# A change to a kernel

A Trainium2 kernel in raw Bass. Each change is traced through the code before it is run; then its result is given, and at the end why.

## The inputs

From the reference program:

~~~python
D_MODEL = 1024
BATCH = 1
SEQ = 256
DEPTH = 2
GRID_W = 64
CTX_LEN = 256
A_WIDTH = D_MODEL // 4
A_GROUPS = 4
A_GDIM = A_WIDTH // A_GROUPS
CHUNK = 128
B_HEAD_DIM = 64
B_HEADS = (D_MODEL // 2) // B_HEAD_DIM
B_KV_HEADS = B_HEADS // 4
B_WIDTH = B_HEADS * B_HEAD_DIM
WINDOW = 128
BLOCK = 128
C_V_DIM = 64
C_QK_DIM = C_V_DIM // 2
C_HEADS = (D_MODEL // 4) // C_V_DIM
C_WIDTH = C_HEADS * C_V_DIM
Q_BLOCK = 128
MIX_WIDTH = A_WIDTH + B_WIDTH + C_WIDTH
PROJ_SIZES = (2 * A_WIDTH, B_WIDTH, B_KV_HEADS * B_HEAD_DIM, B_KV_HEADS * B_HEAD_DIM,
              C_HEADS * 2 * C_QK_DIM, C_HEADS * 2 * C_QK_DIM, C_WIDTH)
PROJ_WIDTH = sum(PROJ_SIZES)
D_FF = 256 * ((8 * D_MODEL // 3 + 255) // 256)
CONV_W = 3
ROPE_BASE = 10000.0
EPS = 1e-6
N_MIXERS = 2
N_HEADS = 8
KV_HEADS = 2
GROUP = N_HEADS // KV_HEADS
HEAD_DIM = D_MODEL // N_HEADS
Q_DIM = N_HEADS * HEAD_DIM
KV_DIM = KV_HEADS * HEAD_DIM
AXIS_DIM = HEAD_DIM // 2
AXIS_PAIRS = AXIS_DIM // 2
D_FF_2 = 2816
def setup_inputs(seed=0):
    out = dict(first_inputs(seed))
    for name, value in second_inputs(seed + 1).items():
        if name != "x":
            out[name + "_2"] = value
    return out
def setup_inputs(seed=0):
    import zlib
    import numpy as np
    out = dict(_drawn_inputs(seed))
    spreads = {}
    factors = {'b_ada': 3.798,
     'norm1_g': 8.0,
     'norm2_g': 8.0,
     'a_bs': 8.0,
     'b_qnorm': 8.0,
     'b_knorm': 8.0,
     'b_sink': 8.0,
     'c_qnorm': 8.0,
     'c_knorm': 8.0,
     'c_lam': 8.0,
     'c_subln': 56.928,
     'conv_b': 8.0,
     'g_pre_mix_2': 3.428,
     'g_post_mix_2': 21.528,
     'g_post_ffn_2': 23.712,
     'g_q_2': 21.843,
     'g_k_2': 23.475,
     'b_pool_2': 64.0,
     'pool_scale_2': 29.264,
     'conv_b_2': 28.447,
     'b_mod_2': 3.312,
     'g_pre_ffn_2': 7.162}
    for name, (base, spread) in spreads.items():
        noise = np.random.default_rng([zlib.crc32(name.encode()), seed]).standard_normal(out[name].shape)
        drawn = base * np.exp(spread * noise) if base else spread * noise
        out[name] = __import__('jax').numpy.asarray(drawn.astype(out[name].dtype))
    for name, factor in factors.items():
        out[name] = (out[name] * factor).astype(out[name].dtype)
    return out
~~~

## The kernel

This version passes the check below. Parts that the changes do not touch are left out, as marked.

~~~python
import math
from contextlib import ExitStack
import numpy as np
import concourse.bass as bass
from concourse import mybir
F32, F32R, BF16 = mybir.dt.float32, mybir.dt.float32r, mybir.dt.bfloat16
ALU = mybir.AluOpType
ACT = mybir.ActivationFunctionType
AX = mybir.AxisListType
P = 128
D = 1024
KT = D // P
SEQ = 256
D_FF = 2816
FT = D_FF // P
EPS = 1e-6
NLAYER = 4
IS_L = [True, True, False, False]
TN = [512, 512, 512, 256]
TT = [512, 256, 256, 256]
# ... lines 21 to 24 left out
NUP = 2 * FT
DOWN_KT = [6, 5, 6, 5]
# ... lines 27 to 32 left out
TPROJ = [16, 16, 12, 8]
LAYER_TILES = [TPROJ[l] + NOUT[l] + NUP + KT for l in range(NLAYER)]
TBASE = [sum(LAYER_TILES[:l]) for l in range(NLAYER + 1)]
TOUT0 = [TBASE[l] + TPROJ[l] for l in range(NLAYER)]
TUP0 = [TOUT0[l] + NOUT[l] for l in range(NLAYER)]
TDOWN0 = [TUP0[l] + NUP for l in range(NLAYER)]
# ... lines 39 to 43 left out
ROUNDS = [(0, "n1"), (0, "n2"), (1, "n1"), (1, "n2"), (2, "n1"), (2, "p1"), (2, "n2"), (2, "p2"),
          (3, "n1"), (3, "p1"), (3, "n2"), (3, "p2")]
ROUND = {k: i for i, k in enumerate(ROUNDS)}
# ... lines 47 to 61 left out
LT = {"c64": 0, "s64": 256, "c32": 512, "s32": 768, "perm64": 1024, "perm32": 1152, "mask0": 1280, "mask1": 1408}
# ... lines 63 to 74 left out
def stat_cols(l):
# ... lines 76 to 78 left out
    for n in names:
        kind, nh, nt, _ = qk_kind(l, n)
# ... lines 81 to 85 left out
def build(nc, A):
    ctx = ExitStack()
    with ctx:
        origin = (nc.sbuf_base + 31) // 32 * 32
        top = [origin]
        def sb(name, shape, dt=F32, at=None):
            size = 4
            for s in shape[1:]:
                size *= s
            if dt == BF16:
                size //= 2
            if at is None:
                at = top[0]
                top[0] += (size + 31) // 32 * 32
            return nc.alloc_sbuf_tensor_at(name, shape, dt, offset=at)
        X = sb("X", [P, KT, 512])
        HH = sb("HH", [P, KT, 512], F32R)
        HL = sb("HL", [P, KT, 512], F32R)
# ... lines 104 to 109 left out
        SQ = sb("SQ", [P, 2, 512], at=yat)
        NT = sb("NT", [P, 2, 512], at=yat + 4096)
        VEC = sb("VEC", [P, NVEC])
        CST = sb("CST", [P, NCST])
        MOD = sb("MOD", [P, 192, 2])
# ... lines 115 to 120 stand in the diff
        SK = sb("SK", [P, 2, 8])
        w0 = top[0]
        assert w0 + 90112 <= nc.sbuf_usable_end, (w0, nc.sbuf_usable_end)
        MIDH = {t: sb(f"MIDH{t}", [P, FT, t], F32R, at=w0) for t in (256, 512)}
        MIDL = {t: sb(f"MIDL{t}", [P, FT, t], F32R, at=w0 + FT * t * 4) for t in (256, 512)}
        MW = sb("MW", [P, 4, 8, 512], at=w0)
        LP = sb("LP", [P, 2, 4, 32], at=w0 + 65536)
# ... lines 128 to 132 left out
        VB = sb("VB", [P, 4, P], at=w0 + 51200)
        VC = sb("VC", [P, 4, 256], at=w0 + 53248)
        AU = sb("AU", [P, 2, 512], at=w0 + 57344)
        AV = sb("AV", [P, 4, 256], at=w0 + 61440)
        OT = sb("OT", [P, 4, 768], at=w0 + 65536)
        TAB = sb("TAB", [P, 1536], at=w0 + 77824)
# ... lines 139 to 147 left out
        YB = sb("YB", [P, KT, 256], at=w0 + 57344)
# ... lines 149 to 152 left out
        banks = [ctx.enter_context(nc.psum_tensor(f"B{i}", [P, 512], F32)) for i in range(8)]
        GB, MODP, STAT, RB = banks[4], banks[5], banks[6], banks[7]
        def sem(name):
            return ctx.enter_context(nc.semaphore(name))
        vec_in, cst_in, x_in, ctx2_in, lam_in = sem("vec_in"), sem("cst_in"), sem("x_in"), sem("ctx2_in"), sem("lam_in")
        tab_in = [sem(f"tab_in{l}") for l in range(NLAYER)]
        raw_ready = [sem(f"raw_ready{s}") for s in range(4)]
        hi_done, lo_done, blk_used, drained = sem("hi_done"), sem("lo_done"), sem("blk_used"), sem("drained")
        mw_ready = [sem(f"mw_ready{c}") for c in range(4)]
# ... lines 162 to 166 left out
        sq_ready, stat_mm, rs_ready, rr_ready, rb_ready = (sem("sq_ready"), sem("stat_mm"), sem("rs_ready"),
                                                           sem("rr_ready"), sem("rb_ready"))
        nt_ready, nh_ready, nl_ready, resid = sem("nt_ready"), sem("nh_ready"), sem("nl_ready"), sem("resid")
        affine, tap0, silu_done, prod, mid_hi, mid_lo = (sem("affine"), sem("tap0"), sem("silu_done"), sem("prod"),
# ... lines 171 to 186 left out
        def cst(name, k=0, n=1):
            return CST[:, CCOL[name] + k:CCOL[name] + k + n]
        ident = CST[:, CCOL["ident"]:CCOL["ident"] + P]
        epsc = cst("eps")
        def mod(l, part, kt, cond=0):
            return MOD[:, 48 * l + 8 * part + kt, cond:cond + 1]
        segs = {512: 2, 256: 1}
        def affine_base(l):
# ... lines 195 to 202 stand in the diff
            for l in range(NLAYER):
                if n < BASE[l + 1]:
                    if n >= DOWN0[l]:
                        return DOWN_KT[(n - DOWN0[l]) % 4]
# ... lines 207 to 215 left out
        def token_major(l, name):
            return name[:2] in ("bv", "cv", "av") if IS_L[l] else name[0] == "v"
# ... lines 218 to 252 left out
        SBANK = [banks[0], banks[1], banks[4]]
        OBANK = [banks[6], banks[7]]
        mt_base = [0, 8, 12]
        def mix_groups(l):
            if IS_L[l]:
# ... lines 258 to 263 stand in the diff
            sp.dma_start(CST[:], A["cst"]).then_inc(cst_in, 16)
# ... lines 265 to 273 stand in the diff
                if not (isinstance(n4, int) and n4 == 0):
                    sp.wait_ge(lo_done, 4 * n4 - 3 + s)
                sp.dma_start(RAW[s][:, 0:kts, :].rearrange("p a b -> p (a b)"), src).then_inc(raw_ready[s], 16)
            for l in range(NLAYER):
# ... lines 278 to 285 stand in the diff
                    with sp.Fori(0, 2, 1) as i:
                        for s in range(4):
                            load(OUT0[l] // 4 + i, s, A["wout"][bass.ds((8 * l + 4 * i + s) * P, P), :], 8)
                else:
                    for s in range(4):
                        load(BASE[l] // 4, s, A["wpool"][P * s:P * s + P, :], 4)
                with sp.Fori(0, NUP // 4, 1) as i:
                    for s in range(4):
                        load(UP0[l] // 4 + i, s, A["wup"][bass.ds((NUP * l + 4 * i + s) * P, P), :], 8)
                with sp.Fori(0, KT, 1) as m:
                    for s in range(4):
                        k0 = sum(DOWN_KT[:s])
                        load(DOWN0[l] // 4 + m, s,
                             A["wdn"][bass.ds((KT * l + m) * P, P), k0 * P:(k0 + DOWN_KT[s]) * P], DOWN_KT[s])
            for kt in range(KT):
                sp.wait_ge(resid, 8 * 3 + kt + 1)
                sp.dma_start(A["out"][:, 256 * kt:256 * kt + 256], X[:, kt, 0:256]).then_inc(stored, 16)
            sp.wait_ge(stored, 16 * KT)
        @block.gpsimd
        def _(gp):
            gp.dma_start(LP[:].rearrange("p a b c -> p (a b c)"), A["lam"]).then_inc(lam_in, 16)
            def unit(g2, s, row):
                if not (isinstance(g2, int) and g2 == 0):
                    gp.wait_ge(gw_used, 2 * g2 - 1 + s)
                gp.dma_start(GW[s][:].rearrange("p a b -> p (a b)"), A["wmod1"][bass.ds(row, P), :]
                             if not isinstance(row, int) else A["wmod1"][row:row + P, :]).then_inc(gw_ready[s], 16)
            def tables(l):
                if l:
                    gp.wait_ge(blk_used, BASE[l])
                if IS_L[l]:
                    gp.dma_start(TAB[:], A["tab_l"]).then_inc(tab_in[l], 16)
                    gp.dma_start(WST[:].rearrange("p a b -> p (a b)"), A["ws"][P * l:P * l + P, :]).then_inc(
                        tab_in[l], 16)
                    gp.dma_start(BS[:].rearrange("p a b -> p (a b)"), A["bs"][P * l:P * l + P, :]).then_inc(
                        tab_in[l], 16)
                elif l == 2:
                    gp.wait_ge(nl_ready, 8 * ROUND[1, "n1"] + 8)
                    gp.dma_start(X[:, :, 256:512], A["ctx2"].rearrange("p (k t) -> p k t", k=KT)).then_inc(ctx2_in, 16)
                    gp.dma_start(TAB[:, 0:640], A["tab_s"]).then_inc(tab_in[l], 16)
                else:
                    gp.dma_start(CNT[:].rearrange("p a b -> p (a b)"), A["cnt"]).then_inc(tab_in[l], 16)
            def spread(l):
                names = qk_names[l]
                col, _, _ = scols[l]
                gp.wait_ge(qrr, l + 1)
                for q, name in enumerate(names):
                    _, nh, nt, _ = qk_kind(l, name)
                    c = 120 + col[name]
                    k = total([9, 9, 10], l) + q
                    if q >= 2:
                        gp.wait_ge(qrb, k - 1)
# ... lines 337 to 354 left out
        def _(act):
            act_f = nc.scalar.activation
            def hi_split(n4, s, kts):
                act.wait_ge(raw_ready[s], 16 * n4 + 16)
                if not (isinstance(n4, int) and n4 == 0):
                    act.wait_ge(blk_used, 4 * n4 - 3 + s)
                act_f(WH[s][:, 0:kts, :], RAW[s][:, 0:kts, :], ACT.Copy).then_inc(hi_done, 1)
# ... lines 362 to 364 left out
            def row_out(c):
# ... lines 366 to 371 left out
                act_f(ROW[:], GB[:], ACT.Copy).then_inc(gb_ev, 1)
            def squares(key, kt):
                l, which = key
                r = ROUND[key]
                t = TN[l] if which == "n1" else TT[l]
                if r == 0:
# ... lines 378 to 395 stand in the diff
                act_f(SQ[:, kt % 2, 0:t], src, ACT.Square).then_inc(sq_ready, 1)
            def roots(key):
                l, which = key
                r = ROUND[key]
                nt = (TN[l] if which == "n1" else TT[l]) // P
                act.wait_ge(stat_mm, 8 * r + 8)
                if r:
                    act.wait_ge(rr_ready, r)
                act_f(RS[:, 0:nt], STAT[:, 0:nt], ACT.Sqrt, scale=1.0 / D, bias=epsc).then_inc(rs_ready, 1)
            def norm_hi(key):
                l, which = key
                t = TN[l] if which == "n1" else TT[l]
                part = 0 if which == "n1" else 3
                base = norm_count[ROUND[key]]
                for kt in range(KT):
                    act.wait_ge(nt_ready, base + kt + 1)
                    for s in range(segs[t]):
                        out = HG[:, kt, :] if key == (3, "n1") else HH[:, kt, 256 * s:256 * s + 256]
                        ins = act_f(out, NT[:, kt % 2, 256 * s:256 * s + 256],
# ... lines 415 to 425 stand in the diff
                qi = 0
                nq = total([9, 9, 10], l)
                dst = {"bv": (VB, 0), "cv0": (VC, 0), "cv1": (VC, 1), "av0": (AV, 0), "av1": (AV, 1),
                       "v0": (SV, 0), "v1": (SV, 1)}
                for b, name in enumerate(names):
                    n = BASE[l] + b
                    bank = banks[b % 4]
                    t = proj_tokens(l, name)
                    act.wait_ge(blk_used, n + 1)
                    if name in qk_names[l]:
# ... lines 436 to 439 left out
                        act_f(SQ[:, qi % 2, 0:t], bank[:, 0:t], ACT.Square).then_inc(qsq, 1)
                        act_f(out, bank[:, 0:t], ACT.Copy).then_inc(drained, 1)
# ... lines 442 to 453 left out
                if IS_L[l]:
# ... lines 455 to 459 left out
                    for k in range(3):
                        src = ident if k == 0 else TAB[:, LT[f"mask{k - 1}"]:LT[f"mask{k - 1}"] + P]
# ... lines 462 to 468 left out
            def attention(l):
                its = ITEMS[l]
                ub, ib, gbs = total(NUNIT, l), total(NITEM, l), total(NGROUP, l)
                def exps(it):
                    for m in range(len(it["maps"])):
# ... lines 474 to 476 left out
                        if u >= 4:
                            first = next(j for j in its if j["u"] <= u - 4 < j["u"] + len(j["maps"]))
# ... lines 479 to 497 left out
                if IS_L[l]:
                    nq = TT[l] // P
                    act.wait_ge(c_sq, total([4, 2], l) + nq)
                    act_f(SM[:, 544:544 + 4 * nq], SM[:, 528:528 + 4 * nq], ACT.Sqrt, scale=1.0 / 64,
                          bias=epsc).then_inc(c_rs, 1)
                for j, (qt, c, n, m) in enumerate(mix_groups(l)):
                    act.wait_ge(mt_mm, mt_base[l] + j + 1)
                    out = HH[:, m:m + n, P * qt:P * qt + P]
                    src = banks[2 + j % 2][:, 0:n * P].rearrange("p (a b) -> p a b", b=P)
                    if IS_L[l] and c == 512:
                        ins = act_f(out, src, ACT.Copy, scale=LAM[:, l, 3:4])
                    else:
                        ins = act_f(out, src, ACT.Copy)
                    ins.then_inc(m_hi, 1)
# ... lines 512 to 521 stand in the diff
                t = TT[l]
                def body(i, last):
                    for j in range(2):
                        s0 = 2 * j
                        pair = 2 * i + j
                        pg = pairs_base(l) + pair
                        n4 = UP0[l] // 4 + i
                        yg, yv = Y[:, 2 * j, 0:t], Y[:, 2 * j + 1, 0:t]
                        g_w = (lambda k: VEC[:, bass.ds(VCOL[l, "cw"] + (NUP if IS_L[l] else FT) * k + pair, 1)]) \
                            if not isinstance(i, int) else (lambda k: vec(l, "cw", (NUP if IS_L[l] else FT) * k + pair))
                        cbg = vec(l, "cb", pair) if isinstance(i, int) else VEC[:, bass.ds(VCOL[l, "cb"] + pair, 1)]
                        act.wait_ge(mid_lo, pg + 1)
                        act.wait_ge(blk_used, 4 * n4 + s0 + 1)
                        act_f(yg, banks[s0][:, 0:t], ACT.Identity, scale=g_w(1), bias=cbg).then_inc(affine, 1)
                        split(n4, s0, last)
                        act.wait_ge(drained, TUP0[l] + 4 * i + s0 + 1)
                        act_f(yg, yg, ACT.Silu).then_inc(silu_done, 1)
                        act.wait_ge(blk_used, 4 * n4 + s0 + 2)
                        if IS_L[l]:
                            v_w = vec(l, "cw", NUP + FT + pair) if isinstance(i, int) else \
                                VEC[:, bass.ds(VCOL[l, "cw"] + NUP + FT + pair, 1)]
                            cbv = vec(l, "cb", FT + pair) if isinstance(i, int) else \
                                VEC[:, bass.ds(VCOL[l, "cb"] + FT + pair, 1)]
                            act_f(yv, banks[s0 + 1][:, 0:t], ACT.Identity, scale=v_w, bias=cbv).then_inc(affine, 1)
                        split(n4, s0 + 1, last)
                        if IS_L[l]:
                            act.wait_ge(prod, pg + 1)
                        else:
                            act.wait_ge(drained, TUP0[l] + 4 * i + s0 + 2)
                        mid = MIDH[t][:, pair, :] if isinstance(i, int) else MIDH[t][:, bass.ds(pair, 1), :]
                        act_f(mid, yv if isinstance(i, int) else Y[:, 2 * j + 1:2 * j + 2, 0:t], ACT.Copy).then_inc(
                            mid_hi, 1)
                        if l == 0:
# ... lines 555 to 568 stand in the diff
                                    banks[a][:, 0:256].unsqueeze(1)
                                act_f(yb, src, ACT.Copy).then_inc(drained, 1)
                            if last and a == 1:
                                ahead(DOWN0[l] + 4 * (2 * i + a) + s)
                            else:
                                hi_split(n4 + 1, s, DOWN_KT[s])
                            if l == 0:
# ... lines 576 to 591 stand in the diff
                if l < 3:
                    proj(l)
                    attention(l)
                    w_out(l)
                else:
                    for kt in range(KT):
                        act.wait_ge(pooled, kt // 2 + 1)
                        act_f(HH[:, kt, 0:256], HG[:, kt, :], ACT.Copy).then_inc(pool_hi, 1)
# ... lines 600 to 609 left out
        def _(dve):
# ... lines 611 to 616 left out
            def lo_split(n4, s, kts):
                dve.wait_ge(hi_done, 4 * n4 + s + 1)
                v.tensor_tensor(WL[s][:, 0:kts, :], RAW[s][:, 0:kts, :], WH[s][:, 0:kts, :].bitcast(F32),
                                ALU.subtract).then_inc(lo_done, 1)
# ... lines 621 to 634 left out
            def roots(r, nt):
                dve.wait_ge(rs_ready, r + 1)
                v.reciprocal(RR[:, 0:nt], RS[:, 0:nt]).then_inc(rr_ready, 1)
                dve.wait_ge(rb_ready, r + 1)
            def norm(key):
# ... lines 640 to 646 stand in the diff
                    for kt in range(KT):
                        if kt >= 2:
                            dve.wait_ge(resid, base + kt - 1)
                        v.scalar_tensor_tensor(out=NT[:, kt % 2, 0:256], in0=YB[:, kt, :],
# ... lines 651 to 657 left out
                base = norm_count[r]
                def lo(kt):
                    dve.wait_ge(nh_ready, base + kt + 1)
# ... lines 661 to 683 left out
            def proj(l):
# ... lines 685 to 696 left out
                ntq = TT[l] // P
                if IS_L[l]:
                    dve.wait_ge(drained, TBASE[l] + 14)
                    v.tensor_tensor(AVS[:, 0:ntq, :], AV[:, 0:ntq, :], AV[:, 0:ntq, :], ALU.mult).then_inc(av_sq, 1)
                    dve.wait_ge(av_sq, 2 * l + 1)
# ... lines 702 to 709 stand in the diff
                v.reciprocal(SM[:, 120:120 + end], SM[:, 0:end]).then_inc(qrr, 1)
                if IS_L[l]:
                    v.tensor_tensor(AV[:, 0:ntq, :].rearrange("p a (g c) -> p (a g) c", c=64),
                                    AV[:, 0:ntq, :].rearrange("p a (g c) -> p (a g) c", c=64),
                                    SM[:, 224:224 + 4 * ntq].unsqueeze(2).broadcast_to((P, 4 * ntq, 64)),
# ... lines 715 to 718 left out
                def rope(q):
                    name = names[q]
                    kind, nh, nt, gain = qk_kind(l, name)
# ... lines 722 to 735 left out
                for q, name in enumerate(names):
                    kind, nh, nt, gain = qk_kind(l, name)
# ... lines 738 to 745 left out
                if IS_L[l]:
                    for b in range(2):
# ... lines 748 to 750 left out
                        bank = banks[4] if b == 0 else banks[7]
# ... lines 752 to 758 left out
            def attention(l):
# ... lines 760 to 792 left out
                def group(it):
                    g, qt, kind = it["grp"], it["qt"], it["kind"]
                    bank = OBANK[g % 2]
# ... lines 796 to 840 left out
                for j, (qt, c, n, m) in enumerate(mix_groups(l)):
# ... lines 842 to 844 left out
                    src = banks[2 + j % 2][:, 0:n * P].rearrange("p (a b) -> p a b", b=P)
# ... lines 846 to 868 left out
            def w_up(l):
# ... lines 870 to 873 left out
                def body(i, last):
                    for j in range(2):
# ... lines 876 to 906 left out
                        if isinstance(i, int):
                            v.tensor_tensor(MIDL[t][:, pair, :], yv, MIDH[t][:, pair, :].bitcast(F32),
                                            ALU.subtract).then_inc(mid_lo, 1)
                        else:
                            v.tensor_tensor(MIDL[t][:, bass.ds(pair, 1), :], Y[:, 2 * j + 1:2 * j + 2, 0:t],
                                            MIDH[t][:, bass.ds(pair, 1), :].bitcast(F32),
                                            ALU.subtract).then_inc(mid_lo, 1)
                loop(dve, FT // 2, body)
            def w_down(l):
                def body(i, last):
                    for a in range(2):
                        for s in range(4):
                            n4 = DOWN0[l] // 4 + 2 * i + a
                            if s == 3 and IS_L[l]:
                                dve.wait_ge(blk_used, 4 * n4 + s + 1)
                                residual(l, 5, 2 * i + a, banks[a])
                            if last and a == 1:
# ... lines 924 to 937 stand in the diff
                    k0 = 2 * g
                    if h == 0:
                        lo_, hi_ = 1, PADW
                        left, right = PW[a][:, k0:, 0:PADW - 1], PW[a][:, k0:, 1:PADW]
                    else:
                        lo_, hi_ = lo_ + h, hi_ - h
                        left, right = PW[a][:, k0:, lo_ - h:hi_ - h], PW[a][:, k0:, lo_ + h:hi_ + h]
# ... lines 945 to 947 left out
                    v.tensor_tensor(HG[:, k0:k0 + 2, :], s, HG[:, k0:k0 + 2, :], ALU.subtract).then_inc(pooled, 1)
                for kt in range(KT):
                    dve.wait_ge(pool_hi, kt + 1)
                    v.tensor_tensor(HL[:, kt, 0:256], HG[:, kt, :], HH[:, kt, 0:256].bitcast(F32),
                                    ALU.subtract).then_inc(nl_ready, 1)
                for o in range(KT):
                    dve.wait_ge(blk_used, BASE[3] + o // 2 + 1)
                    v.tensor_scalar(YB[:, o, :], banks[o % 4][:, 0:256], vec(3, "bpool", o), vec(3, "pscale", o),
                                    ALU.add, ALU.mult).then_inc(drained, 1)
                    if o % 2:
                        ahead(BASE[3] + o // 2)
            v.memset(CV[:, 4 * KT:], 0.0).then_inc(cv_ready, 1)
# ... lines 960 to 967 stand in the diff
            for l in range(2):
                v.tensor_reduce(LAM[:, l, 0:2], LPM[:, l], AX.X, ALU.add).then_inc(lam_dots, 1)
            for l in range(2):
                dve.wait_ge(lam_exp, l + 1)
                link(v.tensor_tensor(LAM[:, l, 2:3], LAM[:, l, 1:2], LAM[:, l, 0:1], ALU.subtract))
                link(v.tensor_scalar(LAM[:, l, 2:3], LAM[:, l, 2:3], -LAM_INIT[l], None, ALU.add))
                v.tensor_scalar(SK[:, l, :], vec(l, "sink", 0, 8), 1.0 / SCALE["b"], None, ALU.mult)
# ... lines 975 to 980 stand in the diff
            dve.wait_ge(mod_add, 1)
            derive(0, 0)
            for l in range(NLAYER):
# ... lines 984 to 986 left out
                norm((l, "n1"))
# ... lines 988 to 992 left out
                    pool(l)
                if not IS_L[l]:
# ... lines 995 to 1002 stand in the diff
                    v.tensor_tensor(MOD[:, 48:192, :].rearrange("p a b -> p (a b)"),
                                    MOD[:, 48:192, :].rearrange("p a b -> p (a b)"), MODP[:, 96:384],
                                    ALU.add).then_inc(mod_add, 1)
                    dve.wait_ge(mod_add, 3)
                if not IS_L[l]:
                    norm((l, "p2"))
# ... lines 1009 to 1016 stand in the diff
                    mm(bank[:, 0:t], wh, b, start=False, stop=False)
                    ins = mm(bank[:, 0:t], wl, a, start=False, stop=stop and k == kts - 1)
                return ins
            def products_tok(s, bank, t):
                for q in range(t // P):
                    cols = slice(P * q, P * q + P)
                    for k in range(8):
                        mm(bank[:, cols], HH[:, k, cols], WH[s][:, k, :], start=k == 0, stop=False)
                        mm(bank[:, cols], HH[:, k, cols], WL[s][:, k, :], start=False, stop=False)
                        ins = mm(bank[:, cols], HL[:, k, cols], WH[s][:, k, :], start=False, stop=k == 7)
                return ins
            def unit(c, u, W, ready, count):
                pe.wait_ge(ready, count)
# ... lines 1030 to 1040 left out
            def col_sums(c, col, second):
                pe.wait_ge(gb_ev, c + 1)
                sel = cst("sel", 2 * second, 2)
                for j in range(4):
                    out = MODP[:, col + 2 * j:col + 2 * j + 2] if isinstance(col, int) else \
# ... lines 1046 to 1061 stand in the diff
                ins.then_inc(rb_ready, 1)
            def proj(l):
                names = proj_names[l]
                base = norm_count[ROUND[l, "n1"]]
# ... lines 1066 to 1068 left out
                def sums(name):
                    q = qi[0]
                    kind, nh, nt, _ = qk_kind(l, name)
                    pe.wait_ge(qsq, nq + q + 1)
                    w = {"b": cst("blk64", 0, 2), "c": cst("blk32", 0, 4), "s": cst("ones")}[kind]
                    for t in range(nt):
                        c = col[name] + nh * t
                        ins = mm(STAT[:, c:c + nh], SQ[:, q % 2, P * t:P * t + P], w, start=True, stop=True)
                    ins.then_inc(qstat, 1)
                    qi[0] += 1
                for b, name in enumerate(names):
                    n = BASE[l] + b
# ... lines 1081 to 1091 stand in the diff
                    if l == 0:
                        if b % 2 == 0 and b:
                            col_sums(3 + b // 2, 8 * (3 + b // 2), 0)
# ... lines 1095 to 1102 left out
                pe.wait_ge(drained, TBASE[l] + TPROJ[l])
# ... lines 1104 to 1111 left out
                for q, name in enumerate(qk_names[l]):
                    nt = qk_kind(l, name)[2]
# ... lines 1114 to 1122 left out
                if IS_L[l]:
                    pe.wait_ge(vn_ready, l + 1)
                    for b in range(2):
                        bank = banks[4] if b == 0 else banks[7]
# ... lines 1127 to 1132 left out
            def attention(l):
# ... lines 1134 to 1142 left out
                def scores(it):
                    a, b = it["keys"]
                    qt = it["qt"]
                    for m, (q, k) in enumerate(it["maps"]):
# ... lines 1147 to 1149 left out
                        bank = SBANK[u % 3]
# ... lines 1151 to 1192 left out
                if IS_L[l]:
                    pe.wait_ge(ot_ready, total([4, 2], l) + TT[l] // P)
                for j, (qt, c, n, m) in enumerate(mix_groups(l)):
                    if j >= 2:
                        pe.wait_ge(m_lo, mlo_base(l) + j - 1)
                    for k in range(n):
                        ins = nc.tensor.transpose(banks[2 + j % 2][:, P * k:P * k + P],
                                                  out[:, qt, c + P * k:c + P * k + P], ident)
                    ins.then_inc(mt_mm, 1)
            def mlo_base(l):
                return [2, 12, 16][l]
# ... lines 1204 to 1221 stand in the diff
                    n4 = UP0[l] // 4 + i
# ... lines 1223 to 1229 stand in the diff
                                col_sums(c - 1, 192 + 8 * i, 1)
# ... lines 1231 to 1237 stand in the diff
            def w_down(l):
                t = TT[l]
                def body(i, last):
                    for a in range(2):
                        n4 = DOWN0[l] // 4 + 2 * i + a
# ... lines 1243 to 1250 stand in the diff
                                if b in (2, 4, 6):
# ... lines 1252 to 1266 stand in the diff
                    norm_sums((l, "n1"))
                if l < 3:
                    proj(l)
                    attention(l)
                    w_out(l)
                else:
                    base = norm_count[ROUND[3, "n1"]]
                    for b in range(4):
                        pe.wait_ge(lo_done, BASE[3] + b + 1)
                        pe.wait_ge(nl_ready, base + 2 * b + 2)
                        for e in range(2):
                            o = 2 * b + e
                            if o >= 4:
                                pe.wait_ge(drained, TBASE[3] + o - 3)
                            ins = products(b, 2, banks[o % 4], 256, k0=2 * b, w0=2 * e)
                        ins.then_inc(blk_used, 1)
# ... lines 1283 to 1316 left out
def _blocks(w, kts=KT):
# ... lines 1318 to 1406 left out
~~~

## The check

Each version is built for the chip and then run in the instruction-level simulator with its race detector on. The run must end, and the outputs must be finite and agree with the reference within bounds. A version can fail by a data race, a semaphore race, a deadlock, NaN or inf, wrong values, a read of memory that it has not written, or a refusal by the build. The simulator fills memory that was never written with NaN and refuses most reads of bytes that still belong to an earlier tile.

## Change 1, to the kernel above

~~~diff
--- before.py
+++ after.py
@@ -115,6 +115,7 @@
         CV = sb("CV", [P, 4 * KT + 28])
         ROW = sb("ROW", [P, 512])
         DER = sb("DER", [P, 4, KT, 2])
+        WARM = sb("WARM", [P, 16])
         RS = sb("RS", [P, 4])
         RR = sb("RR", [P, 4])
         LAM = sb("LAM", [P, 2, 4])
@@ -195,8 +196,10 @@
             return sum((2 if IS_L[m] else 1) * FT for m in range(l))
         def pairs_base(l):
             return FT * l
-        def loop(eng, n, body):
-            with eng.Fori(0, n - 1, 1) as i:
+        def loop(eng, n, body, peel=False):
+            if peel:
+                body(0, False)
+            with eng.Fori(1 if peel else 0, n - 1, 1) as i:
                 body(i, False)
             body(n - 1, True)
         def block_kts(n):
@@ -258,6 +261,10 @@
                 return [(qt, c, n, m) for qt in range(TT[l] // P) for c, n, m in ((0, 4, 2), (512, 2, 6))]
             return [(qt, c, 4, c // P) for qt in range(2) for c in (0, 512)]
         norm_count = [8 * sum(w[0] == "n" for _, w in ROUNDS[:r]) for r in range(len(ROUNDS))]
+        LATE = [k for k in ROUNDS if k == (3, "p1") or not IS_L[k[0]] and k[1] == "n2" or k == (3, "n1")]
+        def norm_after(l, which):
+            key = {"out": (l, "n2" if IS_L[l] else "p1"), "down": (l + 1, "n1") if IS_L[l] else (l, "p2")}[which]
+            return ROUND[key], TN[key[0]] if key[1] == "n1" else TT[key[0]]
         block = ctx.enter_context(nc.Block())
         @block.sync
         def _(sp):
@@ -265,9 +272,6 @@
             sp.dma_start(VEC[:], A["vec"]).then_inc(vec_in, 16)
             sp.dma_start(MOD[:].rearrange("p a b -> p (a b)"), A["bmod"]).then_inc(vec_in, 16)
             sp.dma_start(CV[:, 0:4 * KT], A["cvec"]).then_inc(cst_in, 16)
-            for c in range(4):
-                sp.dma_start(MW[:, c].rearrange("p a b -> p (a b)"), A["wmod0"][P * c:P * c + P, :]).then_inc(
-                    mw_ready[c], 16)
             sp.dma_start(X[:, :, 0:256], A["x"].rearrange("p (k t) -> p k t", k=KT)).then_inc(x_in, 16)
             sp.dma_start(X[:, :, 256:512], A["ctx"].rearrange("p (k t) -> p k t", k=KT)).then_inc(x_in, 16)
             def load(n4, s, src, kts):
@@ -278,8 +282,12 @@
                 if l < 3:
                     base = sum(NPROJ[:l])
                     if l == 0:
-                        for s in range(4):
-                            load(0, s, A["wproj"][s * P:s * P + P, :], 8)
+                        for c in range(4):
+                            sp.dma_start(MW[:, c].rearrange("p a b -> p (a b)"), A["wmod0"][P * c:P * c + P, :]
+                                         ).then_inc(mw_ready[c], 16)
+                            if c in (1, 2):
+                                for s in (2 * c - 2, 2 * c - 1):
+                                    load(0, s, A["wproj"][s * P:s * P + P, :], 8)
                     with sp.Fori(0 if l else 1, NPROJ[l] // 4, 1) as i:
                         for s in range(4):
                             load(BASE[l] // 4 + i, s, A["wproj"][bass.ds((base + 4 * i + s) * P, P), :], 8)
@@ -378,18 +386,11 @@
                     if kt == 0:
                         act.wait_ge(x_in, 32)
                 elif which[0] == "p":
-                    first = TDOWN0[l] if which == "p2" else TOUT0[l] if l == 2 else TBASE[l]
-                    act.wait_ge(drained, first + kt + 1)
-                elif which == "n2" and IS_L[l]:
-                    act.wait_ge(drained, TOUT0[l] + kt + 1)
-                elif which == "n1" and IS_L[l - 1]:
-                    act.wait_ge(drained, TDOWN0[l - 1] + kt + 1)
+                    act.wait_ge(drained, TBASE[l] + kt + 1)
                 elif which == "n1":
                     act.wait_ge(resid, 8 * POST[l - 1, "p2"] + kt + 1)
                 else:
                     act.wait_ge(resid, 8 * POST[l, "p1"] + kt + 1)
-                if key == (2, "n1") and kt == 0:
-                    act.wait_ge(ctx2_in, 16)
                 if 8 * r + kt >= 2:
                     act.wait_ge(stat_mm, 8 * r + kt - 1)
                 src = YB[:, kt, :] if which[0] == "p" else X[:, kt, 0:t]
@@ -415,11 +416,30 @@
                                     ACT.Identity, bias=mod(l, part, kt, s))
                     ins.then_inc(nh_ready, 1)
             def norm(key):
-                for kt in range(KT):
-                    squares(key, kt)
-                roots(key)
+                if key in LATE:
+                    for kt in range(KT):
+                        squares(key, kt)
+                if key != (0, "n1"):
+                    roots(key)
                 if key[1][0] == "n":
                     norm_hi(key)
+            def warm(func):
+                act_f(WARM[:, warmed[0]:warmed[0] + 1], epsc, func)
+                warmed[0] += 1
+            def tile_squares(l, which, m, a, bank):
+                r, t = norm_after(l, which)
+                if l == 1 and which == "down" and isinstance(m, int):
+                    act.wait_ge(ctx2_in, 16)
+                act.wait_ge(stat_mm, 8 * r + m - 1)
+                if not IS_L[l]:
+                    act_f(SQ[:, a, 0:t], bank[:, 0:t], ACT.Square).then_inc(sq_ready, 1)
+                    return
+                act.wait_ge(drained, (TOUT0[l] if which == "out" else TDOWN0[l]) + m + 1)
+                if isinstance(m, int):
+                    act_f(SQ[:, a, 0:t], X[:, m, 0:t], ACT.Square).then_inc(sq_ready, 1)
+                else:
+                    act_f(SQ[:, a:a + 1, 0:t], X[:, bass.ds(m, 1), 0:t], ACT.Square).then_inc(sq_ready, 1)
+            warmed = [0]
             def proj(l):
                 names = proj_names[l]
                 col, split, end = scols[l]
@@ -512,10 +532,16 @@
             def w_out(l):
                 for m in range(NOUT[l]):
                     n = OUT0[l] + m
+                    bank = banks[(TOUT0[l] + m) % 4]
+                    if m == 6:
+                        warm(ACT.Sqrt)
                     if not IS_L[l]:
                         act.wait_ge(blk_used, n + 1)
-                        act_f(YB[:, m, :], banks[(TOUT0[l] + m) % 4][:, 0:256], ACT.Copy).then_inc(drained, 1)
+                        tile_squares(l, "out", m, m % 2, bank)
+                        act_f(YB[:, m, :], bank[:, 0:256], ACT.Copy).then_inc(drained, 1)
                     ahead(n)
+                    if IS_L[l]:
+                        tile_squares(l, "out", m, m % 2, bank)
                     if l == 0 and m in (3, 7):
                         row_out(12 + m // 4)
             def w_up(l):
@@ -555,14 +581,18 @@
                             row_out(14 + 2 * i + j)
                 def split(n4, s, last):
                     hi_split(n4 + 1, s, DOWN_KT[s] if last else 8)
+                warm(ACT.Silu)
                 loop(act, FT // 2, body)
             def w_down(l):
                 def body(i, last):
+                    if last:
+                        warm(ACT.Sqrt)
                     for a in range(2):
                         for s in range(4):
                             n4 = DOWN0[l] // 4 + 2 * i + a
                             act.wait_ge(blk_used, 4 * n4 + s + 1)
                             if s == 3 and not IS_L[l]:
+                                tile_squares(l, "down", 2 * i + a, a, banks[a])
                                 o = TDOWN0[l] + 2 * i + a
                                 yb = YB[:, 2 * i + a, :] if isinstance(i, int) else YB[:, bass.ds(2 * i + a, 1), :]
                                 src = banks[a][:, 0:256] if isinstance(i, int) else \
@@ -576,16 +606,22 @@
                                 b = 4 * a + s
                                 if b in (1, 3, 5):
                                     row_out(36 + 3 * i + b // 2)
-                loop(act, KT // 2, body)
+                            if s == 3 and IS_L[l]:
+                                tile_squares(l, "down", 2 * i + a, a, banks[a])
+                loop(act, KT // 2, body, peel=True)
             act.wait_ge(cst_in, 32)
             act.wait_ge(cv_ready, 1)
             act_f(CV[:, 0:4 * KT], CV[:, 0:4 * KT], ACT.Silu).then_inc(cv_ready, 1)
-            for s in range(4):
-                hi_split(0, s, 8)
             for l in range(2):
                 act.wait_ge(lam_dots, l + 1)
                 act_f(LAM[:, l, 0:2], LAM[:, l, 0:2], ACT.Exp).then_inc(lam_exp, 1)
+            for kt in range(KT):
+                squares((0, "n1"), kt)
+            roots((0, "n1"))
             for c in range(4):
+                if c >= 2:
+                    hi_split(0, 2 * c - 4, 8)
+                    hi_split(0, 2 * c - 3, 8)
                 row_out(c)
             for l in range(NLAYER):
                 norm((l, "n1"))
@@ -640,7 +676,8 @@
                 l, which = key
                 t = TN[l] if which == "n1" else TT[l]
                 r = ROUND[key]
-                roots(r, t // P)
+                if r:
+                    roots(r, t // P)
                 if which[0] == "p":
                     slot = 2 if which == "p1" else 3
                     base = 8 * POST[key]
@@ -702,8 +739,6 @@
                     v.tensor_reduce(SM[:, 240:240 + 4 * ntq],
                                     AVS[:, 0:ntq, :].rearrange("p a (g c) -> p (a g) c", c=64), AX.X,
                                     ALU.add).then_inc(av_sq, 1)
-                    if ntq < 4:
-                        pass
                 dve.wait_ge(qrs, l + 1)
                 if IS_L[l]:
                     link(v.reciprocal(SM[:, 224:224 + 4 * ntq], SM[:, 104:104 + 4 * ntq]))
@@ -924,14 +959,13 @@
                                 ahead(DOWN0[l] + 4 * (2 * i + a) + s)
                             else:
                                 lo_split(n4 + 1, s, DOWN_KT[s])
-                loop(dve, KT // 2, body)
+                loop(dve, KT // 2, body, peel=True)
             def pool(l):
                 nbase = norm_count[ROUND[3, "n1"]]
                 link(v.memset(PW[0][:], 0.0))
                 dve.wait_ge(nh_ready, nbase + 8)
                 link(v.tensor_copy(PW[0][:, :, 8:264], HG[:]))
                 dve.wait_ge(tab_in[3], 16)
-                src, dst, reach = 0, 1, 0
                 order = [(0, 1, 0), (1, 2, 1), (2, 0, 2), (0, 1, 4)]
                 lo_, hi_ = 0, PADW
                 for g, (a, b, h) in enumerate(order):
@@ -960,8 +994,6 @@
             for k in range(2):
                 v.memset(LAM[:, 0, k:k + 1], 0.0).then_inc(mid_lo, 1)
             dve.wait_ge(mid_lo, 2)
-            for s in range(4):
-                lo_split(0, s, 8)
             dve.wait_ge(lam_in, 16)
             dve.wait_ge(vec_in, 32)
             link(v.tensor_tensor(LPM[:], LP[:, :, 0:4:2, :], LP[:, :, 1:4:2, :], ALU.mult))
@@ -975,6 +1007,9 @@
                 v.tensor_scalar(LAM[:, l, 3:4], vec(l, "subln"), 1.0 - LAM_INIT[l], None, ALU.mult).then_inc(
                     lam_ready, 1)
             dve.wait_ge(lam_ready, 2)
+            roots(0, 4)
+            for s in range(4):
+                lo_split(0, s, 8)
             dve.wait_ge(sel_done, 4)
             v.tensor_tensor(MOD[:, 0:16, :].rearrange("p a b -> p (a b)"),
                             MOD[:, 0:16, :].rearrange("p a b -> p (a b)"), MODP[:, 0:32], ALU.add).then_inc(mod_add, 1)
@@ -995,8 +1030,6 @@
                     norm((l, "p1"))
                 norm((l, "n2"))
                 w_up(l)
-                if l == 0:
-                    pass
                 w_down(l)
                 if l == 0:
                     dve.wait_ge(sel_done, 48)
@@ -1009,8 +1042,10 @@
         @block.tensor
         def _(pe):
             mm = nc.tensor.matmul
-            def products(s, kts, bank, t, k0=0, H=HH, L=HL, first=True, stop=True, w0=0):
+            def products(s, kts, bank, t, k0=0, H=HH, L=HL, first=True, stop=True, w0=0, ready=None):
                 for k in range(kts):
+                    if ready:
+                        pe.wait_ge(ready[0], ready[1] + k + 1)
                     a, b = H[:, k0 + k, 0:t], L[:, k0 + k, 0:t]
                     wh, wl = WH[s][:, w0 + k, :], WL[s][:, w0 + k, :]
                     mm(bank[:, 0:t], wh, a, start=first and k == 0, stop=False)
@@ -1046,16 +1081,19 @@
                         MODP[:, bass.ds(col + 2 * j, 2)]
                     ins = mm(out, ROW[:, P * j:P * j + P], sel, start=True, stop=True)
                 ins.then_inc(sel_done, 1)
+            def norm_sum(r, kt, a, t, first):
+                pe.wait_ge(sq_ready, 8 * r + kt + 1)
+                for q in range(t // P):
+                    ins = mm(STAT[:, q:q + 1], SQ[:, a, P * q:P * q + P], cst("ones"), start=first and q == 0,
+                             stop=True, skip_group_check=True)
+                ins.then_inc(stat_mm, 1)
             def norm_sums(key):
                 l, which = key
                 r = ROUND[key]
                 nt = (TN[l] if which == "n1" else TT[l]) // P
-                for kt in range(KT):
-                    pe.wait_ge(sq_ready, 8 * r + kt + 1)
-                    for q in range(nt):
-                        ins = mm(STAT[:, q:q + 1], SQ[:, kt % 2, P * q:P * q + P], cst("ones"),
-                                 start=kt == 0 and q == 0, stop=kt == KT - 1, skip_group_check=True)
-                    ins.then_inc(stat_mm, 1)
+                if key in LATE or r == 0:
+                    for kt in range(KT):
+                        norm_sum(r, kt, kt % 2, P * nt, kt == 0)
                 pe.wait_ge(rr_ready, r + 1)
                 for q in range(nt):
                     ins = nc.tensor.transpose(RB[:, P * q:P * q + P], RR[:, q:q + 1].broadcast_to((P, P)), ident)
@@ -1081,11 +1119,10 @@
                     pe.wait_ge(lo_done, n + 1)
                     if TBASE[l] + b >= 4:
                         pe.wait_ge(drained, TBASE[l] + b - 3)
-                    if b == 0:
-                        pe.wait_ge(nl_ready, base + 8)
                     bank = banks[b % 4]
                     t = proj_tokens(l, name)
-                    ins = products_tok(n % 4, bank, t) if token_major(l, name) else products(n % 4, 8, bank, t)
+                    ins = products_tok(n % 4, bank, t) if token_major(l, name) else \
+                        products(n % 4, 8, bank, t, ready=(nl_ready, base) if b == 0 else None)
                     ins.then_inc(blk_used, 1)
                     if b and names[b - 1] in qk_names[l]:
                         sums(names[b - 1])
@@ -1204,18 +1241,22 @@
             def w_out(l):
                 if not NOUT[l]:
                     return
+                r, t = norm_after(l, "out")
                 pe.wait_ge(m_lo, mlo_base(l) + len(mix_groups(l)))
                 for m in range(8):
                     n = OUT0[l] + m
                     pe.wait_ge(lo_done, n + 1)
                     pe.wait_ge(drained, TOUT0[l] + m - 3)
                     products(n % 4, 8, banks[(TOUT0[l] + m) % 4], TT[l]).then_inc(blk_used, 1)
+                    if m:
+                        norm_sum(r, m - 1, (m - 1) % 2, t, m == 1)
                     if l == 0:
                         if m == 0:
                             pe.wait_ge(mod_add, 2)
                         if m == 4:
                             col_sums(12, 96, 0)
                         chunk_part(12 + m // 4, [m % 4])
+                norm_sum(r, 7, 1, t, False)
             def w_up(l):
                 t = TT[l]
                 def body(i, last):
@@ -1223,7 +1264,7 @@
                     for s in range(4):
                         pe.wait_ge(lo_done, 4 * n4 + s + 1)
                         pe.wait_ge(drained, TUP0[l] + 4 * i + s - 3)
-                        products(s, 8, banks[s], t).then_inc(blk_used, 1)
+                        products(s, 8, banks[s], t, ready=(nl_ready, nbase) if s == 0 else None).then_inc(blk_used, 1)
                         if l == 0:
                             c = 14 + 2 * i + s // 2
                             if s == 0:
@@ -1231,7 +1272,7 @@
                             if s == 2:
                                 col_sums(c - 1, 96 + 8 * i + 8, 0)
                             chunk_part(c, [0, 1] if s % 2 == 0 else [2, 3])
-                pe.wait_ge(nl_ready, norm_count[ROUND[l, "n2"]] + 8)
+                nbase = norm_count[ROUND[l, "n2"]]
                 loop(pe, FT // 2, body)
                 if l == 0:
                     col_sums(35, 192 + 88, 1)
@@ -1243,8 +1284,12 @@
                         pe.wait_ge(drained, TDOWN0[l] + 2 * i + a - 1)
                         for s in range(4):
                             pe.wait_ge(lo_done, 4 * n4 + s + 1)
-                            products(s, DOWN_KT[s], banks[a], t, k0=sum(DOWN_KT[:s]), H=MIDH[t], L=MIDL[t],
-                                     first=s == 0, stop=s == 3).then_inc(blk_used, 1)
+                            k0 = sum(DOWN_KT[:s])
+                            products(s, DOWN_KT[s], banks[a], t, k0=k0, H=MIDH[t], L=MIDL[t], first=s == 0,
+                                     stop=s == 3, ready=(mid_lo, 2 + FT * l + k0) if isinstance(i, int) and i == 0
+                                     and a == 0 else None).then_inc(blk_used, 1)
+                            if s == 1 and not (isinstance(i, int) and i == 0 and a == 0):
+                                norm_sum(r, 2 * i + a - 1, 1 - a, tn, isinstance(i, int) and i == 0)
                             if l == 0:
                                 b = 4 * a + s
                                 c = 36 + 3 * i + b // 2
@@ -1252,15 +1297,16 @@
                                     col_sums(c - 1, 288 + 8 * (3 * i + b // 2 - 1), 1)
                                 if b < 6:
                                     chunk_part(c, [0, 1] if b % 2 == 0 else [2, 3])
-                pe.wait_ge(mid_lo, 2 + FT * (l + 1))
-                loop(pe, KT // 2, body)
+                r, tn = norm_after(l, "down")
+                loop(pe, KT // 2, body, peel=True)
+                norm_sum(r, 7, 1, tn, False)
+            norm_sums((0, "n1"))
             pe.wait_ge(cv_ready, 2)
             for c in range(4):
                 for u in range(4):
                     ins = unit(c, u, MW[:, c, 2 * u:2 * u + 2, :], mw_ready[c], 16)
                 ins.then_inc(gb_done, 1)
                 col_sums(c, 8 * c, 0)
-            norm_sums((0, "n1"))
             pe.wait_ge(mod_add, 1)
             for l in range(NLAYER):
                 if l:
~~~

### Trace

1. Hunks in order.
 - WARM, 64 bytes per partition, is added. `loop` gains `peel`, which runs `body(0, False)` in Python and starts the Fori at 1. LATE and `norm_after` are added.
 - SP: the MW loads (`mw_ready`) are interleaved with the first four RAW loads (`raw_ready`).
 - ACT `squares` loses its `drained` waits for non-LATE keys, with them `act.wait_ge(ctx2_in, 16)`. `norm` does squares only for LATE. `warm` and `tile_squares` are new (SQ, `sq_ready`, `stat_mm`, `drained`, `ctx2_in`).
 - ACT `w_out`, `w_up`, `w_down`: warm calls and per-tile squares; `w_down` peels. ACT start: round-0 squares and roots come early; `hi_split(0, ..)` moves between `row_out` calls.
 - DVE: `norm` skips roots for round 0, `roots(0, 4)` and `lo_split(0, s)` move, `w_down` peels, dead lines go.
 - PE: `products` takes `ready`, `norm_sum` is split out and issued inside `w_out` and `w_down` (STAT, bank 6), `norm_sums((0, "n1"))` moves ahead of the MW chunks, and block waits on `nl_ready` and `mid_lo` become per-k waits.

2. WARM. Calls per build: `w_out` m == 6 in each layer that has out blocks (at most 4), `w_up` 4, `w_down` 4 (only the one `last` body). That is at most 12, and the tile has 16 columns. Each call writes a fresh column from `epsc`, on ACT, after its `cst_in` wait. Growth is 64 bytes; the total cannot be formed from the printed lines.

3. Start-up cycle? PE begins with `norm_sums((0, "n1"))`, which waits `sq_ready` 1. ACT posts it after `act.wait_ge(cst_in, 32)`, `cv_ready`, the LAM Exp (which needs `lam_dots` from DVE) and `x_in` 32. DVE reaches `lam_dots` from `lam_in` and `vec_in` alone, since `lo_split(0, s)` has moved below. ACT roots waits `stat_mm` 8 and posts `rs_ready` 1; DVE `roots(0, 4)` posts `rr_ready` 1; PE transposes and posts `rb_ready` 1; DVE goes on. PE's reads of CST follow `sq_ready`, which follows ACT's `cst_in` wait, so those bytes are ordered.
 - Then PE runs chunks 0 and 1, and ACT does `row_out(0)`, `row_out(1)`, `hi_split(0, 0)` and `hi_split(0, 1)`. Those need `raw_ready`, which SP issues with no wait (`n4` is the int 0). No cycle appears here.

4. `w_out`, layers 0 and 1. PE at m issues products m, then `norm_sum(m - 1)`, waiting `sq_ready` 8r + m. ACT gives that after `drained` TOUT0 + m, the DVE residual of tile m - 1, whose products PE has already issued. ACT at m waits `stat_mm` 8r + m - 1, i.e. the sums of tile m - 2, which used the same SQ slot; PE issued those after products m - 1. At m = 0 the target is 8r - 1, met by earlier rounds. At m = 7 PE's trailing `norm_sum(r, 7, 1, t, False)` closes the count at 8r + 8.
 - STAT is bank 6, also OBANK[0]. PE waits `ot_ready` before the mix transposes and `m_lo` before w_out, so the group outputs have been consumed.

5. `w_down`, layer 0. First trip peeled, i = 0: at a = 0 PE waits `mid_lo` 2 + k0 + k + 1, rising to 24 at s = 3 (k0 = 17, k = 4), equal to the removed wait `2 + FT * (l + 1)`. Hence `blk_used` for s = 3 implies every MIDL is written, and SQ may be rewritten even if Y shares its bytes (the `yat` lines are left out).
 - At a = 1, s = 1 PE runs `norm_sum(r, 0, 0, tn, True)`, needing the ACT square that follows ACT's s = 3 of a = 0. For layer 0 that needs only `drained` TDOWN0 + 1 and `stat_mm` 8r - 1. A middle trip, i = 2, a = 0: sums of tile 3 in slot 1, matching `a` = 1 at m = 3. Last: tile 7, slot 1. Layer 0 passes.

6. `w_down`, layer 1. `norm_after(1, "down")` gives key (2, "n1"), r = 4, t = 512. The square reads X columns 256 to 511 too, which must hold the second context. ACT therefore has: `if l == 1 and which == "down" and isinstance(m, int): act.wait_ge(ctx2_in, 16)`. The first int m is m = 0, from the peeled body, a = 0, s = 3. Who raises `ctx2_in`, and when?
 - In gpsimd's `tables(2)`: `if l: gp.wait_ge(blk_used, BASE[l])` comes first, then the `nl_ready` wait, then `gp.dma_start(X[:, :, 256:512], A["ctx2"]...).then_inc(ctx2_in, 16)`. No hunk touches this.
 - `block_kts` uses `n < BASE[l + 1]` with `n >= DOWN0[l]` for layer l's down blocks, so BASE[2] is the count of all blocks through layer 1's last down block. The DMA is thus issued only after PE has finished w_down of layer 1: 8 outputs times 4 blocks, 32 increments after DOWN0[1].

7. Can PE reach BASE[2] while ACT stands at that wait? When ACT stops, it has done `hi_split(n4 + 1, s)` for s = 0..3, so DVE can produce four more WL slots. PE runs a = 1, s = 0 and s = 1, bringing `blk_used` to DOWN0[1] + 6. Then `norm_sum(r, 0, ...)` waits `sq_ready` 8 * 4 + 1 = 33, which only ACT's tile-0 square posts.
 - PE stops there, 26 blocks short of BASE[2]. Gpsimd waits on `blk_used`, ACT on `ctx2_in`, PE on `sq_ready`. Even without the PE sum, PE would need blocks of n4 + 2, which ACT has not split.
 - Before the change the wait was in `squares((2, "n1"), 0)`, after layer 1's w_down, where `blk_used` reaches BASE[2] unaided. The only printed increment of `ctx2_in` is this one; lines 337 to 354 are left out, but nothing printed suggests another.

8. Remaining places, briefly. For layer 2, PE's `norm_sum` and the ACT bank read of `banks[a]` follow `blk_used`; ACT posts `drained` after the Copy, on the same engine, so the bank is not rewritten before. `proj` at b == 0 waits `nl_ready` only when the first name is not token-major; the name lists are left out. None of these comes before layer 1's w_down except proj of layers 0 and 1, and nothing printed there shows a fault.

9. Weighing. The three-way cycle in layer 1's w_down (ACT on `ctx2_in`, gpsimd on `blk_used` BASE[2], PE on `sq_ready` 33) depends on no timing, so every schedule meets it. No race, illegal operand or unwritten read was found on the path before it. The forecast is that the run stops with engines waiting for ever.

Verdict before the run: it deadlocks (chance of passing: 3 in 100).

### Result

The version deadlocked.

~~~text
DeadlockException: Deadlock detected!
simulate(): machine quiescent with 45 timeline(s) still parked — deadlock:
  core 0 I-1017: parked on SemWait { wait: SyncWait { sync_type: semaphore, id: 115, ant_name: Some("blk_used"), wait_mode: sem_ge_imm, wait_value: Some(200), wait_reg: None }, receive_overhead_ns: 8 }
  core 0 I-11957: parked on SemWait { wait: SyncWait { sync_type: semaphore, id: 133, ant_name: Some("sq_ready"), wait_mode: sem_ge_imm, wait_value: Some(33), wait_reg: None }, receive_overhead_ns: 29 }
  core 0 I-15129: parked on SemWait { wait: SyncWait { sync_type: semaphore, id: 114, ant_name: Some("lo_done"), wait_mode: se
~~~

## Trying a fix

Steps 6 and 7 found it: `blk_used` 200 is BASE[2], the wait in `tables(2)` ahead of the `ctx2_in` DMA, and `sq_ready` 33 is PE's tile-0 sum. The `lo_done` line is cut. The DMA must be issued after its `nl_ready` 24 wait, before `blk_used`.

~~~diff
--- before.py
+++ after.py
@@ -319,4 +319,7 @@
                              if not isinstance(row, int) else A["wmod1"][row:row + P, :]).then_inc(gw_ready[s], 16)
             def tables(l):
+                if l == 2:
+                    gp.wait_ge(nl_ready, 8 * ROUND[1, "n1"] + 8)
+                    gp.dma_start(X[:, :, 256:512], A["ctx2"].rearrange("p (k t) -> p k t", k=KT)).then_inc(ctx2_in, 16)
                 if l:
                     gp.wait_ge(blk_used, BASE[l])
@@ -328,6 +331,4 @@
                         tab_in[l], 16)
                 elif l == 2:
-                    gp.wait_ge(nl_ready, 8 * ROUND[1, "n1"] + 8)
-                    gp.dma_start(X[:, :, 256:512], A["ctx2"].rearrange("p (k t) -> p k t", k=KT)).then_inc(ctx2_in, 16)
                     gp.dma_start(TAB[:, 0:640], A["tab_s"]).then_inc(tab_in[l], 16)
                 else:
~~~

`nl_ready` 24 ends layer 1's first norm, long before its `w_down`, so `ctx2_in` no longer depends on ACT's squares. The TAB load keeps its `blk_used` guard. The DMA now overlaps layer 1's residual updates, which likely touch only columns 0 to 255, since TT[1] is 256; left-out lines decide that. Layers 2 and 3 have not yet run and may hide a second fault. A pass is likely. Chance of passing: 84 in 100.

The patched version passed the check.

The pass confirms that the cycle is gone with the `ctx2_in` DMA ahead of the `blk_used` wait; the patched version was not run on a chip. It cures the fault: gpsimd keeps both waits and the TAB load still follows both, while the `ctx2_in` DMA no longer follows the `blk_used` wait. That DMA still depends, through `nl_ready` 24, on ACT's squares of round 2; it no longer depends on the squares behind ACT's own `ctx2_in` wait. Nothing of the change is given up, and no other printed place needs mending. The forecast's view of the residual's columns rested on left-out lines. No hunk was tested alone.

## Why change 1 failed

The deciding rule comes from the code: a wait must not precede work on which its own increment depends. Before the change, ACT reached its `ctx2_in` wait only after layer 1's `w_down`, so every down block could be issued while the same gpsimd lines waited. A chip would hang as well: the Trainium skill's hang-debugging page lists unsatisfiable semaphore waits as a cause.

The trace in hindsight. The forecast was right. Steps 6 and 7 decided it, and the passing repair bears them out. Step 7's belief that no other increment of `ctx2_in` exists rested on left-out lines 337 to 354; the result settles it in practice. Step 5's `yat` remark, step 2's space total and step 8's name-list point rested on left-out lines. Step 8's layer 2 point rested on printed lines, but the failing run stopped before layer 2; the patched version, which keeps all the other hunks, passed. The trace named no second fault, and none showed.

To carry over. When a change moves a wait earlier on one engine, find the instruction that raises that semaphore and check that none of its own preceding waits needs progress that now comes after the moved wait.
